# A change to a kernel

A Trainium2 kernel in raw Bass. Each change is traced through the code before it is run; then its result is given, and at the end why.

## The inputs

From the reference program:

~~~python
D_MODEL = 1024
BATCH = 1
SEQ = 512
DEPTH = 2
CHUNK = 64
N_EVEN = (DEPTH + 1) // 2
N_ODD = DEPTH // 2
EPS = 1e-6
POOL_WIDTH = D_MODEL // 2
POOL_WINDOWS = (2, 4, 8, 16)
POOL_N_GROUPS = len(POOL_WINDOWS)
POOL_GROUP = POOL_WIDTH // POOL_N_GROUPS
ATT_HEAD_DIM = 64
ATT_HEADS = (D_MODEL // 2) // ATT_HEAD_DIM
ATT_WIDTH = ATT_HEADS * ATT_HEAD_DIM
ATT_PREV_CHUNKS = 8
REL_CLIP = 256
MIX_IN = POOL_WIDTH + 3 * ATT_WIDTH
MIX_OUT = POOL_WIDTH + ATT_WIDTH
SSM_EXPAND = 2
SSM_D_INNER = SSM_EXPAND * D_MODEL
SSM_HEAD_DIM = 64
SSM_HEADS = SSM_D_INNER // SSM_HEAD_DIM
SSM_GROUPS = 8
SSM_HEADS_PER_GROUP = SSM_HEADS // SSM_GROUPS
SSM_D_STATE = 128
SSM_D_CONV = 4
SSM_CONV_DIM = SSM_D_INNER + 2 * SSM_GROUPS * SSM_D_STATE
SSM_IN = SSM_D_INNER + SSM_CONV_DIM + SSM_HEADS
DT_MIN = 0.001
DT_MAX = 0.1
MOE_GROUPS = 4
MOE_EXPERTS_PER_GROUP = 8
MOE_EXPERTS = MOE_GROUPS * MOE_EXPERTS_PER_GROUP
MOE_TOP_K = 2
MOE_D_FF = D_MODEL // 8
CTX_LEN = 256
GRID_W = 64
def setup_inputs(seed=0):
    out = dict(first_inputs(seed))
    for name, value in second_inputs(seed + 1).items():
        if name != "x":
            out[name + "_2"] = value
    return out
def setup_inputs(seed=0):
    import zlib
    import numpy as np
    out = dict(_drawn_inputs(seed))
    spreads = {}
    factors = {'rel_bias': 3.024,
     'ssm_conv_b': 3.513,
     'moe_b_group': 4.255,
     'moe_b_expert': 4.02,
     'cf_conv_b_2': 8.0,
     'cf_ln_b_2': 8.0,
     'att_sink_2': 8.0}
    for name, (base, spread) in spreads.items():
        noise = np.random.default_rng([zlib.crc32(name.encode()), seed]).standard_normal(out[name].shape)
        drawn = base * np.exp(spread * noise) if base else spread * noise
        out[name] = jnp.asarray(drawn.astype(out[name].dtype))
    for name, factor in factors.items():
        out[name] = (out[name] * factor).astype(out[name].dtype)
    return out
~~~

## The kernel

This version passes the check below. Parts that the changes do not touch are left out, as marked.

~~~python
from contextlib import ExitStack, contextmanager
import concourse.bass as bass
from concourse import mybir
F32 = mybir.dt.float32
ALU = mybir.AluOpType
ACT = mybir.ActivationFunctionType
AX = mybir.AxisListType.X
P = 128
S = 512
L = 256
D = 1024
KD = D // P
EPS = 1e-6
RING = 8
RING2 = 6
BANKS = 8
EXPERTS = 32
LANES = 64
STATIC = EXPERTS // 2
SPARE = (2 * S) // LANES // 2
STEPS = STATIC + SPARE
assert 2 * SPARE * LANES >= 2 * S
# ... lines 23 to 29 stand in the diff
CO = S + 15
VEC_ROWS = [
    ("c", 8), ("norm1_w", 16), ("norm2_w", 16), ("final_norm_w", 8), ("pool_scale", 4), ("c_2", 8),
    ("c_ctx_2", 8), ("norm_w_2", 16), ("final_norm_w_2", 8), ("ssm_norm_w", 16), ("ssm_D", 16), ("pad0", 4),
    ("ada_b", 96), ("cf_conv_b_2", 8), ("cf_ln_w_2", 8), ("cf_ln_b_2", 8), ("ret_gn_w_2", 8),
# ... lines 35 to 44 left out
CONST_COLS = [("ident", P), ("causal", P), ("window", 3 * P), ("rank", 8), ("inv_count", 64), ("sel", 8),
              ("rot", P), ("cos", S), ("sin", S),
              ("dplus", 896), ("dminus", 896), ("to_end", S), ("to_start", S),
              ("prefix", 32), ("thresholds", 7), ("block_no", 2 * SPARE), ("pair_less", 8), ("block_start", STEPS + 1), ("lane", P),
# ... lines 49 to 56 left out
assert CONST_COLS[-9][0] == "prefix"
CONST1_W = CONST["rot"][0]
class Count:
    def __init__(self, eng, key, sems, old, new):
        self.eng, self.key, self.sems, self.old, self.new = eng, key, sems, old, new
        self.n, self.local = {}, {}
        self.loop_name, self.i, self.last = None, None, None
    def landing(self, key, name):
        return self._bump(key, 16, name)
    def step(self, name=None):
        return self._bump(self.key, 1, name)
# ... lines 68 to 70 left out
        at = (key, self.loop_name, book[key])
# ... lines 72 to 77 left out
    def _value(self, at, lag=0):
# ... lines 79 to 85 left out
    def at(self, name, lag=0):
        return self._value(self.old[name], lag) if self.old else 1
    def own(self):
        return self._value(self.last)
    def doer(self, name):
        return self.sems(self.old[name][0] if self.old else self.key)
# ... lines 92 to 103 left out
class Ring:
    def __init__(self, lane):
        self.lane, self.n, self.l, self.parts, self.cut = lane, 0, 0, [], None
    def next(self):
# ... lines 108 to 117 left out
        per = self.lane.old.get(("ring", loop), RING)
# ... lines 119 to 129 left out
    def leave(self, loop, count):
        self.lane.new[("ring", loop)] = self.l
        assert self.l % RING == 0
        self.parts.append((self.n, self.l, count, loop))
        self.n += self.l * count
def program(nc, a, out, upto, old, new):
    ctx = ExitStack()
    with ctx:
        def sb(name, shape, dt=F32):
            return ctx.enter_context(nc.sbuf_tensor(name, shape, dt))
        semaphores = {}
        def sems(key):
            if key not in semaphores:
                semaphores[key] = ctx.enter_context(nc.semaphore(key))
            return semaphores[key]
        xT = sb("xT", [P, KD, S])
        cT = sb("cT", [P, KD, L])
        hT = sb("hT", [P, KD, S + L])
        ring = sb("ring", [P, RING, KD, P])
        vec = sb("vec", [P, VT * P])
        const = sb("const", [P, CONST1_W])
        ones = sb("ones", [P, P])
        cols = sb("cols", [P, 640])
        square = sb("square", [P, 2, S + L])
        rstd = sb("rstd", [P, S + L])
        part_sum = sb("part_sum", [P, 2, 3 * P])
        by_sum = square[:, 0, :].rearrange("p (a n) -> p a n", n=P)
        w_sum = ring[:, RING2:RING, :, :].rearrange("p a k n -> p (a k) n")
        AW = 28672
        arena = sb("arena", [P, AW])
        MODW = AW - 1024
        quad_rows = arena[:, MODW:MODW + S]
        csilu = arena[:, MODW + S:MODW + 2 * S].rearrange("p (v k n) -> p v k n", v=2, k=KD)
        craw = arena[:, MODW - 2 * D:MODW].rearrange("p (t n) -> p t n", t=2)
        psum = ctx.enter_context(nc.psum_tensor("psum", [P, BANKS, S], F32))
        h_dram = [nc.dram_tensor(f"h_dram_{l}", [S, D], F32).ap() for l in range(2)]
# ... lines 166 to 171 stand in the diff
            sems("tensor_done"), sems("scalar_done"), sems("vector_done"), sems("gpsimd_done"))
        vraw_landed, const_landed, xraw_landed, craw_landed = sems("vraw"), sems("const"), sems("xraw"), sems("craw")
        ident_landed = sems("ident_in")
        pool_w_landed, dtb_landed, A_log_landed = sems("pool_w"), sems("dtb"), sems("A_log")
        rw_landed, rb_landed, small_landed = sems("rw"), sems("rb"), sems("small")
        rope_landed, tabs_landed = sems("rope"), sems("tabs")
        acs_out_landed, result_landed = sems("acs_out"), sems("result")
        route_c_landed, h_rows_stored = sems("route_c"), sems("h_rows_stored")
# ... lines 180 to 186 stand in the diff
        bias_landed = [sems(f"bias_{i}") for i in range(2)]
        def V(name, j=0, n=1):
            r = VEC[name] + j
            return vec[:, r:r + n]
        def C(name, lo=0, n=None):
# ... lines 192 to 194 left out
        def col(name, j=0, n=1, rows=P):
            o, w = col_at[name]
            assert j + n <= w
# ... lines 198 to 205 left out
        assert _o <= 640
        class Arena:
            def __init__(self, at=0, end=AW):
                self.at, self.end = at, end
            def take(self, *shape):
                n = 1
                for s in shape:
                    n *= s
                v = arena[:, self.at:self.at + n]
                self.at += n
                assert self.at <= self.end, (self.at, self.end)
                if len(shape) == 2:
                    v = v.rearrange("p (a b) -> p a b", b=shape[1])
                if len(shape) == 3:
                    v = v.rearrange("p (a b c) -> p a b c", b=shape[1], c=shape[2])
                return v
# ... lines 222 to 228 left out
        res = hT[:, :, :].rearrange("p a b -> p (a b)")
        def hT_res(t):
            return res[:, D * t:D * (t + 1)]
# ... lines 232 to 235 left out
        xraw = m0.take(4, D)
# ... lines 237 to 246 left out
        win = [arena[:, win_at + (S + 16) * i:win_at + (S + 16) * (i + 1)] for i in range(2)]
        mE = Arena()
        rows = mE.take(DEEP, D)
        y_rows = mE.take(DEEP, D)
        at_T = mE.at
        rowsT = mE.take(2, 8, P)
        h_tok = arena[:, 0:4 * D].rearrange("p (a b) -> p a b", b=D)
        y_tok = [h_tok, arena[:, 4 * D:8 * D].rearrange("p (a b) -> p a b", b=D)]
        at_e = mE.at
        e_t = mE.take(2, P)
        e_u = mE.take(2, P)
        hid = mE.take(2, P)
        hidT = mE.take(2, P)
        mW = Arena(at=at_T, end=at_e)
        in_lane = mW.take(8, P)
        slot_of = mW.take(S)
        over = mW.take(S)
        mW = Arena(at=at_e, end=mE.at)
# ... lines 265 to 270 stand in the diff
        in_one = mE.take(8, STEPS)
        in_block = mE.take(8, STEPS)
        in_weight = mE.take(8, STEPS)
# ... lines 274 to 280 stand in the diff
        rt = mE.take(4, 36)
        r1 = mE.take(4, 36)
        r2 = mE.take(4, 36)
        r3 = mE.take(4, 36)
        r4 = mE.take(4, 36)
        rs_ = mE.take(12, 4)
# ... lines 287 to 301 stand in the diff
        mM = Arena(end=MODW)
        yT = mM.take(16, S)
        g_x = mM.take(2, 2, S)
        g_bc = mM.take(2, S)
        g_cb = mM.take(1280)
# ... lines 307 to 312 left out
        def spare(i):
            return hT[:, 2 * i:2 * i + 2, S:S + L]
        def halves(row):
            return row.rearrange("p (a b) -> p a b", a=2)
        g_z = [spare(0), spare(1)]
        g_t = [spare(2), spare(3)]
# ... lines 319 to 329 left out
        br_free = arena[:, 4 * CW:8 * CW]
        t_at = AW - 3 * 4 * 3 * P
        T_sum = arena[:, t_at:AW].rearrange("p (t k n) -> p t k n", t=3, k=4)
# ... lines 333 to 339 left out
        v_raw = arena[:, mQ.at - 5 * S:mQ.at - 5 * S + S + L]
# ... lines 341 to 343 left out
        rope = arena[:, rope_at:rope_at + P + 2 * S]
# ... lines 345 to 383 left out
        BY_ORDER = (3, 0, 1, 2)
# ... lines 385 to 433 left out
        def jobname(*x):
            return ("job",) + x
# ... lines 436 to 459 left out
        def _(eng):
            pe = Count(eng, "tensor_done", sems, old, new)
            slots = Ring(pe)
            held = {}
            st = {"j": 0, "l": 0, "names": []}
            def job(*name):
                name = jobname(*name)
                if pe.loop_name is None:
                    b = st["j"] % BANKS
                    st["j"] += 1
                    if b in held:
                        eng.wait_ge(pe.doer(("free",) + held[b]), pe.at(("free",) + held[b]))
# ... lines 472 to 485 left out
            def take(name=None):
                slot, use, _, _ = slots.next()
                if name is not None:
                    new[("slot", name)] = slot
                    new[("use", name)] = use
                eng.wait_ge(weights_landed[slot], pe.at(("landed",) + use))
                return ring[:, slot], ("freed",) + use
# ... lines 493 to 612 left out
            def moe(l):
# ... lines 614 to 619 left out
                def token_rows(t):
                    for half in range(2):
                        b, full = job("h_tok", l, t, half)
                        for j in range(4):
                            mm = nc.tensor.transpose(b[:, j * P:(j + 1) * P], hT[:, 4 * half + j, t * P:(t + 1) * P], C("ident"))
# ... lines 625 to 652 left out
                for q in range(8):
                    mm = nc.tensor.matmul(b[:, 0:STEPS], in_lane[:, q, :], in_block[:, q, :], start=(q == 0), stop=(q == 7))
# ... lines 655 to 657 left out
                for q in range(8):
                    mm = nc.tensor.matmul(b[:, 0:STEPS], in_lane[:, q, :], in_weight[:, q, :], start=(q == 0), stop=(q == 7))
# ... lines 660 to 666 left out
                            mm = nc.tensor.transpose(b[:, j * P:(j + 1) * P], rows[:, i % DEEP, k * P:(k + 1) * P], C("ident"))
                        mm.then_inc(tensor_done, pe.step([full, ("rows_used", l, i)]))
                def up(i):
                    s = ORDER[i]
                    for h in range(2):
# ... lines 672 to 678 stand in the diff
                        for h in range(2):
                            mm = nc.tensor.matmul(b[LANES * h:LANES * h + LANES, 0:2 * P], rowsT[:, i % 2, k, LANES * h:LANES * h + LANES],
                                                  step_weights(s, h, 2 * P * k, 2 * P),
                                                  start=(k == 0), stop=(k == KD - 1), skip_group_check=True)
                    mm.then_inc(tensor_done, pe.step(full))
# ... lines 684 to 687 left out
                def down(i):
                    s = ORDER[i]
                    eng.wait_ge(scalar_done, pe.at(("hidT", l, i)))
                    for n in range(2):
                        b, full = job("y", l, i, n)
                        for h in range(2):
                            w0 = 2 * D + S * n
                            mm = nc.tensor.matmul(b[LANES * h:LANES * h + LANES, :], hidT[:, i % 2, LANES * h:LANES * h + LANES],
                                                  step_weights(s, h, w0, S), start=True, stop=True, skip_group_check=True)
                        mm.then_inc(tensor_done, pe.step([full] + ([("step_done", l, s)] if n else [])))
# ... lines 698 to 700 left out
                for i in range(STEPS):
                    if i + 1 < STEPS:
                        up(i + 1)
                    hid_T(i)
                    if i + 2 < STEPS:
# ... lines 706 to 718 left out
            for c in range(16):
                if c in QUAD_INA:
                    quad_part(*QUAD_INA[c])
                linear(("inA", c), lambda k: hT[:, k, :], ready="n1_0" if c == 0 else None)
# ... lines 723 to 737 left out
            def scoresA(h):
                po, c = 64 * (h % 2), h // 2
                eng.wait_ge(scalar_done, pe.at(("qkA", c)))
                eng.wait_ge(scalar_done, pe.at(("qkA", 4 + c)))
                for t in range(4):
                    b, full = job("scA", h, t)
                    n = P * (t + 1)
                    nc.tensor.matmul(b[:, 0:n], qk[po:po + 64, c, t * P:(t + 1) * P],
                                            qk[po:po + 64, 4 + c, 0:n], start=True, stop=True).then_inc(tensor_done, pe.step(full))
# ... lines 747 to 752 left out
            for h in range(8):
# ... lines 754 to 766 left out
                po = 64 * (h % 2)
# ... lines 768 to 884 left out
            if stage_on(6):
                eng.wait_ge(small_landed, pe.at("small"))
                for l in range(2 if upto > 6 else 1):
# ... lines 888 to 937 left out
                    def att_scores(n, j, z=()):
                        for hh in range(4):
# ... lines 940 to 943 left out
                            po, c = 64 * (h % 2), h // 2
# ... lines 945 to 952 left out
                            nc.tensor.matmul(b[:, 0:L], ql, kd[po:po + 64, j, S:S + L], start=True, stop=True).then_inc(tensor_done, pe.step(full))
# ... lines 954 to 1073 left out
        def _(eng):
            sp = Count(eng, "sync_none", sems, old, new)
            slots = Ring(sp)
            outstanding = {}
            def put(src, dst=None):
                slot, use, before, lag = slots.next()
                if before is not None:
                    eng.wait_ge(tensor_done, sp.at(("freed",) + before, lag=lag))
                to = ring[:, slot] if dst is None else dst(ring[:, slot])
                eng.dma_start(to, src).then_inc(weights_landed[slot], sp.landing(f"weights_{slot}", ("landed",) + use))
            eng.dma_start(const[:, 0:P], a["consts"][:, 0:P]).then_inc(ident_landed, sp.landing("ident_in", "ident"))
            eng.dma_start(vraw, a["vecs"].rearrange("(t p) n -> p t n", p=P)).then_inc(vraw_landed, sp.landing("vraw", "vraw"))
            eng.dma_start(xraw, a["x"].rearrange("b (t p) n -> p (b t) n", p=P)).then_inc(xraw_landed, sp.landing("xraw", "xraw"))
# ... lines 1087 to 1090 left out
            eng.dma_start(const[:, P:], a["consts"][:, P:CONST1_W]).then_inc(const_landed, sp.landing("const", "const"))
# ... lines 1092 to 1094 left out
            for i, c in enumerate(IN_A):
# ... lines 1096 to 1098 left out
                if i == 4:
                    eng.dma_start(craw, a["ctx_2"].rearrange("b (t p) n -> p (b t) n", p=P)).then_inc(craw_landed, sp.landing("craw", "craw"))
# ... lines 1101 to 1104 left out
            def moe(l):
                for e in range(EXPERTS):
                    if e >= HELD:
                        eng.wait_ge(tensor_done, sp.at(("step_done", l, (e - HELD) // 2)))
                    elif e < 2:
                        if e == 0:
# ... lines 1111 to 1130 stand in the diff
                for q in range(4):
                    eng.dma_start(y_tok[0][:, :, 2 * P * q:2 * P * q + 2 * P], y_quarter(l, 0, q)).then_inc(y_back_landed[q], 16)
            if stage_on(2):
                moe(0)
            if stage_on(3):
# ... lines 1136 to 1148 left out
            if stage_on(6):
                for l in range(2 if upto > 6 else 1):
# ... lines 1151 to 1155 left out
                    for one, two in pairs(l):
                        for col_ in (one, two):
# ... lines 1158 to 1160 left out
                            elif col_[0] == "gate":
                                put(block8(w, COL["gates"] + D * col_[3] + P * col_[2]))
                            elif col_[0] == "out2":
# ... lines 1164 to 1166 left out
            for t in range(4):
                eng.wait_ge(scalar_done, sp.at(("res_c", t)))
                eng.dma_start(out[0, t * P:(t + 1) * P, :], hT_res(t)).then_inc(result_landed, sp.landing("result", ("result", t)))
            eng.wait_ge(result_landed, sp.at(("result", 3)))
        @block.scalar
        def _(eng):
            ac = Count(eng, "scalar_done", sems, old, new)
# ... lines 1174 to 1185 left out
                eng.wait_ge(tensor_done, ac.at(("full",) + j))
# ... lines 1187 to 1191 left out
                eng.wait_ge(tensor_done, ac.at(("full",) + j))
# ... lines 1193 to 1216 left out
                    eng.wait_ge(tensor_done, ac.at(("full",) + j))
# ... lines 1218 to 1223 left out
            eng.dma_start(pool_w, a["pool_w"][0].rearrange("g c d -> c g d")).then_inc(pool_w_landed, ac.landing("pool_w", "pool_w"))
            eng.dma_start(col("dtb", rows=32), a["ssm_dt_bias"].rearrange("o h -> h o")).then_inc(dtb_landed, ac.landing("dtb", "dtb"))
            eng.dma_start(col("negA", rows=32), a["ssm_A_log"].rearrange("o h -> h o")).then_inc(A_log_landed, ac.landing("A_log", "A_log"))
            def bias_load(h):
# ... lines 1228 to 1231 left out
                for lo, n in ((0, S - 64), (64, S)):
                    eng.dma_start(bias_s[lo:lo + 64, h % 2, 0:n], a["rel_tiles"][h, lo:lo + 64, 0:n]).then_inc(bias_landed[h % 2], ac.landing(f"bias_{h % 2}", ("biasA", h)))
            def router_load(l):
                eng.dma_start(rw, a["w_router"][l].rearrange("(k p) n -> p k n", p=P)).then_inc(rw_landed, ac.landing("rw", ("rw", l)))
                eng.dma_start(route_c, a["consts"][:, CONST_W - ROUTE_W:CONST_W]).then_inc(route_c_landed, 16)
                eng.dma_start(rb[0:36, :], a["small"][0:1, 36 * l:36 * l + 36].rearrange("o n -> n o")).then_inc(rb_landed, ac.landing("rb", ("rb", l)))
# ... lines 1238 to 1246 left out
            def quad_out(q):
                if q:
                    eng.wait_ge(tensor_done, ac.at(("full",) + jobname("turn", q - 1)))
# ... lines 1250 to 1268 left out
                eng.wait_ge(tensor_done, ac.at(("full",) + j))
# ... lines 1270 to 1282 left out
            for h in range(8):
                for t in range(4):
                    j = jobname("ptA", h, t)
                    eng.wait_ge(tensor_done, ac.at(("full",) + j))
                    if h >= 1:
                        eng.wait_ge(tensor_done, ac.at(("full",) + jobname("oA", h - 1)))
# ... lines 1289 to 1292 left out
                po = 64 * (h % 2)
# ... lines 1294 to 1298 left out
            def moe(l):
                for t in range(4):
# ... lines 1301 to 1303 left out
                    eng.dma_start(h_dram[l][t * P:(t + 1) * P, :], h_tok[:, t, :]).then_inc(h_rows_stored, 16)
# ... lines 1305 to 1310 left out
                        eng.wait_ge(tensor_done, ac.at(("full",) + j))
# ... lines 1312 to 1327 left out
            if stage_on(3):
# ... lines 1329 to 1339 left out
                eng.dma_start(acs_dram, dtT[0:32, 1, :]).then_inc(acs_out_landed, ac.landing("acs_out", "acs_out"))
                def acs_load(h):
# ... lines 1342 to 1345 left out
                    eng.dma_start(acs_b[:, h % 2, :], acs_dram[h:h + 1, :].broadcast_to([P, S])).then_inc(acs_row_landed[h % 2], ac.landing(f"acs_row_{h % 2}", ("acs_row", h)))
# ... lines 1347 to 1357 left out
                    eng.wait_ge(tensor_done, ac.at(("full",) + j))
# ... lines 1359 to 1373 left out
                        eng.wait_ge(tensor_done, ac.at(("full",) + j))
# ... lines 1375 to 1404 left out
                eng.wait_ge(tensor_done, ac.at(("full",) + j))
# ... lines 1406 to 1420 left out
                eng.wait_ge(tensor_done, ac.at(("full",) + j))
# ... lines 1422 to 1428 left out
            if stage_on(6):
# ... lines 1430 to 1465 left out
                    eng.wait_ge(tensor_done, ac.at(("full",) + j))
                    copy(halved(dst, 0, nb), flat(bank(j), nb)).then_inc(scalar_done, ac.step([("free",) + j, name + ("0",)]))
                for l in range(2 if upto > 6 else 1):
# ... lines 1469 to 1474 left out
                    for c in range(4):
# ... lines 1476 to 1482 left out
                            eng.wait_ge(tensor_done, ac.at(("full",) + j))
                            act(cu[:, c % 2, 15 + o:15 + o + w], bank(j)[:, 0:w], ACT.Tanh, scale=0.5).then_inc(scalar_done, ac.step([("free",) + j, ("cf_t", l, c, tag)]))
                        for n, q in ATT_AFTER[c]:
                            to, name = {"att_k": (k_raw, ("k_raw", l)), "att_v": (v_raw, ("v_raw", l)),
# ... lines 1487 to 1506 left out
                            eng.wait_ge(tensor_done, ac.at(("full",) + j))
# ... lines 1508 to 1518 left out
                            eng.wait_ge(tensor_done, ac.at(("full",) + jobname("av", l, *rounds[r - 1])))
# ... lines 1520 to 1527 left out
                                eng.wait_ge(tensor_done, ac.at(("full",) + jn))
# ... lines 1529 to 1533 left out
                        eng.wait_ge(tensor_done, ac.at(("full",) + jn))
# ... lines 1535 to 1642 left out
        def _(eng):
            ve = Count(eng, "vector_done", sems, old, new)
            v = nc.vector
            def ts(out_, in0, s1, s2=None, op0=ALU.mult, op1=None):
                if op1 is None:
                    return v.tensor_scalar(out_, in0, s1, None, op0)
                return v.tensor_scalar(out_, in0, s1, s2, op0, op1)
# ... lines 1650 to 1663 left out
            def w_sums(a, b):
                wa, wb = landed(a), landed(b)
                last = before_sums(a)
                kd_, to = depth(a), sum_tile(a)
# ... lines 1668 to 1673 left out
            def w_sum_4(a, b):
                slot = old.get(("slot", a), 0)
                last = before_sums(a)
                kd_, to = depth(a), sum_tile(a)
# ... lines 1678 to 1681 left out
            def combine(a, b, mid=None):
# ... lines 1683 to 1689 left out
                to = flat(bank(ja0), nb) if dst is None else halved(dst, 0, nb)
# ... lines 1691 to 1699 left out
                to = flat(bank(jb1), nb) if dst_b is None else halved(dst_b, 1, nb)
# ... lines 1701 to 1703 left out
                to = flat(bank(ja1), nb) if dst is None else halved(dst, 1, nb)
# ... lines 1705 to 1721 left out
            def modulated(name, w, scale, shift, src, ctx_part=None):
# ... lines 1723 to 1728 left out
                for k in range(KD + 1):
                    if k < KD:
                        stt(hT[:, k, 0:S], src(k), col("A", k), rstd[:, 0:S]).then_inc(vector_done, ve.step([("hs", name, k)] + ([] if ctx_part else [("rstd_used", name)])))
                    if k >= 1:
                        eng.wait_ge(vector_done, ve.at(("hs", name, k - 1)))
                        ts(hT[:, k - 1, 0:S], hT[:, k - 1, 0:S], shift(k - 1), op0=ALU.add).then_inc(vector_done, ve.step(("h", name, k - 1)))
                if ctx_part:
                    modulated_ctx(name, ctx_part[1])
            def modulated_ctx(name, shift):
                eng.wait_ge(scalar_done, ve.at(("rstd", name, "c")))
                for k in range(KD + 1):
                    if k < KD:
                        stt(hT[:, k, S:S + L], cT[:, k, :], col("A2", k), rstd[:, S:S + L]).then_inc(vector_done, ve.step([("hcs", name, k), ("rstd_used", name)]))
                    if k >= 1:
                        eng.wait_ge(vector_done, ve.at(("hcs", name, k - 1)))
                        ts(hT[:, k - 1, S:S + L], hT[:, k - 1, S:S + L], shift(k - 1), op0=ALU.add).then_inc(vector_done, ve.step(("hc", name, k - 1)))
# ... lines 1745 to 1751 left out
            for i, nm in enumerate(("c", "c_2", "c_ctx_2")):
                eng.wait_ge(scalar_done, ve.at(("tanh_c", i)))
                ts(col("ctmp", 8 * i, 8), col("ctmp", 8 * i, 8), 0.5, 0.5, ALU.mult, ALU.add).then_inc(vector_done, ve.step())
# ... lines 1755 to 1757 left out
            ts(col("Dh", 0, 16), V("ssm_D", 0, 16), 0.5).then_inc(vector_done, ve.step())
            ts(col("nwh", 0, 16), V("ssm_norm_w", 0, 16), 0.5).then_inc(vector_done, ve.step())
            eng.wait_ge(tensor_done, ve.at(("full",) + jobname("xT", KD - 1)))
# ... lines 1761 to 1791 left out
            def pool_out():
                for g in range(4):
                    b, free = full("poolA", g)
                    ts(aT[:, g, :], b, V("pool_scale", g)).then_inc(vector_done, ve.step([free, ("aoutA", g)]))
            def smA(h):
                eng.wait_ge(bias_landed[h % 2], ve.at(("biasA", h)))
                for t in range(4):
                    b, free = full("scA", h, t)
                    n = P * (t + 1)
                    if h >= 2:
                        eng.wait_ge(tensor_done, ve.at(("full",) + jobname("ptA", h - 2, t)))
# ... lines 1803 to 1806 left out
            def nrA(h):
# ... lines 1808 to 1811 left out
                for t in range(4):
                    pr = prob[h % 2][t][:, 0:P * (t + 1)]
                    ts(pr, pr, col("stat", 32 + t)).then_inc(vector_done, ve.step(("probA", h, t)))
# ... lines 1815 to 1840 left out
            def route(l):
                b, free = full("route", l)
                eng.wait_ge(rb_landed, ve.at(("rb", l)))
                ts(logitT[0:36, :], b[0:36, :], rb[0:36, :], op0=ALU.add).then_inc(vector_done, ve.step([free, ("biased", l)]))
# ... lines 1845 to 1854 left out
                ts(r1[:, :, 4:8], r1[:, :, 0:4], 0.0, op0=ALU.is_equal).then_inc(vector_done, ve.step())
# ... lines 1856 to 1903 left out
                ts(over[0:32, :], pos[0:32, :], float(LANES), op0=ALU.is_gt).then_inc(vector_done, ve.step())
# ... lines 1905 to 1912 left out
                ts(e_col[0:32, 3:4], e_col[0:32, 3:4], float(LANES), R("spare_slot", 32), ALU.mult, ALU.add).then_inc(vector_done, ve.step())
# ... lines 1914 to 1916 left out
                ts(slot_of[0:32, :], over[0:32, :], R("first_slot", 32), op0=ALU.add).then_inc(vector_done, ve.step(("slot_of", l)))
                ts(spare_t[0:32, 0, :], R("block_no", 32), e_col[0:32, 2:3], op0=ALU.is_ge).then_inc(vector_done, ve.step(("ended", l)))
# ... lines 1919 to 1925 left out
                tt(passed[:, :, :], place[:, 0, :].unsqueeze(2).broadcast_to([P, 8, STEPS + 1]),
                   R("block_start").unsqueeze(1).broadcast_to([P, 8, STEPS + 1]), ALU.is_ge).then_inc(vector_done, ve.step())
                eng.wait_ge(vector_done, ve.own())
                red(place[:, 1, :], passed[:, :, :], ALU.add).then_inc(vector_done, ve.step())
                tt(in_one[:, :, :], passed[:, :, 0:STEPS], passed[:, :, 1:STEPS + 1], ALU.subtract).then_inc(vector_done, ve.step())
                eng.wait_ge(vector_done, ve.own())
                ts(place[:, 2, :], place[:, 1, :], -float(P), float(P), ALU.mult, ALU.add).then_inc(vector_done, ve.step())
                tt(in_block[:, :, :], in_one[:, :, :], R("pair_less").unsqueeze(2).broadcast_to([P, 8, STEPS]), ALU.mult).then_inc(vector_done, ve.step(("in_block", l)))
# ... lines 1934 to 1939 left out
                ts(block_t[:, 1, :], b[:, 0:STEPS], float(NO_PAIR), op0=ALU.add).then_inc(vector_done, ve.step(free))
                eng.wait_ge(vector_done, ve.own())
                ts(block_t[:, 2, :], block_t[:, 1, :], float(S), -float(S), ALU.is_ge, ALU.mult).then_inc(vector_done, ve.step())
# ... lines 1943 to 1948 left out
                ts(spare_t[:, 1, :], b[:, 0:2 * SPARE], float(P), R("row_no"), ALU.mult, ALU.add).then_inc(vector_done, ve.step(free))
# ... lines 1950 to 1954 left out
                ts(rs_[:, 6, :], rs_[:, 4, :], 1.0, op0=ALU.add).then_inc(vector_done, ve.step())
                eng.wait_ge(vector_done, ve.own())
                tt(rs_[:, 7, :], rs_[:, 5, :], rs_[:, 6, :], ALU.mult).then_inc(vector_done, ve.step())
                eng.wait_ge(vector_done, ve.own())
                v.reciprocal(rs_[:, 8, :], rs_[:, 7, :]).then_inc(vector_done, ve.step())
                eng.wait_ge(vector_done, ve.own())
                tt(rs_[:, 9, :], rs_[:, 8, :], rs_[:, 4, :], ALU.mult).then_inc(vector_done, ve.step())
# ... lines 1962 to 1968 stand in the diff
                def hidden(i):
                    s = ORDER[i]
                    eng.wait_ge(scalar_done, ve.at(("e_t", l, i)))
                    b, free = full("up", l, i)
                    eng.wait_ge(vector_done, ve.own())
                    stt(e_u[:, i % 2, :], e_t[:, i % 2, :], 1.0, b[:, 0:P], ALU.add, ALU.mult).then_inc(vector_done, ve.step())
                    eng.wait_ge(vector_done, ve.own())
                    stt(hid[:, i % 2, :], e_u[:, i % 2, :], w_slot[:, s:s + 1], b[:, P:2 * P], ALU.mult, ALU.mult).then_inc(vector_done, ve.step([free, ("hid", l, i)]))
                hidden(0)
                for i in range(STEPS):
                    if i + 1 < STEPS:
# ... lines 1980 to 1997 left out
            if stage_on(3):
# ... lines 1999 to 2001 left out
                ts(dtT[0:32, 0, :], b[0:32, :], col("dtb", rows=32), op0=ALU.add).then_inc(vector_done, ve.step([free, "dt_v"]))
# ... lines 2003 to 2007 left out
                ts(dtT[0:32, 1, :], dtT[0:32, 0, :], col("negA", rows=32), -1.0, ALU.mult, ALU.mult).then_inc(vector_done, ve.step())
# ... lines 2009 to 2012 left out
                def conv_tap(g, n, tap):
                    b, free = full("ssm", g, n, "x")
                    dst, chunk = ssm_dst(g, n), ssm_chunk(g, n)
                    if tap == 3:
                        if n in ("B", "C") and g >= 1:
                            eng.wait_ge(tensor_done, ve.at(("full",) + jobname("cb", g - 1, 3)))
                        if n in ("x0", "x1") and g >= 2:
                            eng.wait_ge(vector_done, ve.at(("yd", g - 2, int(n[1]))))
                        ts(dst, b, V("ssm_conv_w", 96 + chunk), V("ssm_conv_b", chunk), ALU.mult, ALU.add).then_inc(vector_done, ve.step(("tap", g, n, 3)))
# ... lines 2022 to 2083 left out
                ts(dtTok[:, :, 0:32], bv[:, :, 0:32], 0.5).then_inc(vector_done, ve.step())
# ... lines 2085 to 2146 left out
            if stage_on(5):
# ... lines 2148 to 2155 left out
                for k in range(KD + 1):
                    if k < KD:
                        stt(hT[:, k, 0:S], xT[:, k, :], col("A", k), rstd[:, 0:S]).then_inc(vector_done, ve.step([("hs", name, k), ("rstd_used", name)]))
                    if k >= 1:
                        eng.wait_ge(vector_done, ve.at(("hs", name, k - 1)))
                        ts(hT[:, k - 1, 0:S], hT[:, k - 1, 0:S], M2(0, k - 1), op0=ALU.add).then_inc(vector_done, ve.step(("h", name, k - 1)))
# ... lines 2162 to 2164 left out
            if stage_on(6):
# ... lines 2166 to 2170 left out
                ts(col("lgm", 0, 16), col("lg", 0, 16), -float(P)).then_inc(vector_done, ve.step())
                ts(col("lgp", 0, 16), col("lg", 0, 16), float(P)).then_inc(vector_done, ve.step())
                ts(col("hlb", 0, 8), V("cf_ln_b_2", 0, 8), 0.5).then_inc(vector_done, ve.step())
# ... lines 2174 to 2189 left out
                for l in range(2 if upto > 6 else 1):
# ... lines 2191 to 2208 left out
                    def conv(c, k0=0, k1=32):
                        acc = br[:, 8 + c, 0:w_]
                        for k in range(k0, min(k1, 32)):
                            eng.wait_ge(vector_done, ve.own())
                            if k == 0:
                                ts(acc, cu[:, c % 2, 0:w_], cw(0, c)).then_inc(vector_done, ve.step())
                            elif k < 31:
                                stt(acc, cu[:, c % 2, k:k + w_], cw(k, c), acc, ALU.mult, ALU.add).then_inc(vector_done, ve.step(("cu_free", l, c + 2) if k == 30 else None))
                            else:
                                ts(acc, acc, 0.5, V("cf_conv_b_2", 4 * l + c), ALU.mult, ALU.add).then_inc(vector_done, ve.step(("cf_conv", l, c)))
# ... lines 2219 to 2243 left out
                    def att_max(r, n, j):
# ... lines 2245 to 2251 left out
                                eng.wait_ge(tensor_done, ve.at(("full",) + jobname("pt2", l, 4 * pj + hh, pn, "x")))
# ... lines 2253 to 2264 left out
                        ts(col("stat", 32 * q + 4, 4), col("stat", 32 * q, 4), -1.0).then_inc(vector_done, ve.step())
                        tt(col("stat", 32 * q + 12, 4), sink, col("stat", 32 * q, 4), ALU.subtract).then_inc(vector_done, ve.step(("nm2", l, n, j)))
                    def att_norm(r, n, j):
# ... lines 2268 to 2274 left out
                        for hh in range(4):
                            pr = pr2[q][:, hh, 0:w]
                            ts(pr, pr, col("stat", 32 * q + 20 + hh)).then_inc(vector_done, ve.step(("pr2", l, n, 4 * j + hh)))
# ... lines 2278 to 2291 left out
                    eng.wait_ge(tensor_done, ve.at(("full",) + jobname("pt2", l, 7, x_tiles(l)[-1], "x")))
# ... lines 2293 to 2298 left out
                    if l == 0:
                        eng.wait_ge(tensor_done, ve.at(("full",) + jobname("att_z", l, 0, "x0")))
# ... lines 2301 to 2310 left out
                    def decay(h):
# ... lines 2312 to 2314 left out
                        ts(dstrip, dminus, col("lg", lb)).then_inc(vector_done, ve.step())
# ... lines 2316 to 2338 left out
                    def sc_conv(c):
# ... lines 2340 to 2347 left out
                        ts(y, sc_u[:, c % 2, 0:w_], wv(0)).then_inc(vector_done, ve.step())
# ... lines 2349 to 2411 left out
                    for c in range(4):
                        t_ = br[:, 8 + c, 0:w_]
                        eng.wait_ge(scalar_done, ve.at(("cf_tt", l, c)))
                        ts(t_, t_, -1.0, V("cf_ln_b_2", 4 * l + c), ALU.mult, ALU.add).then_inc(vector_done, ve.step())
# ... lines 2416 to 2423 left out
                    for vv in range(2):
                        ts(col("hg", 8 * vv, 8), M2(2, 0, 8, vv), 0.5).then_inc(vector_done, ve.step())
# ... lines 2426 to 2436 left out
                    def branch_sums(i):
                        at = lambda k0, h: br[:, 4 * i + k0:4 * i + k0 + 2, 0:2 * nbl * P].rearrange("p k (b h n) -> p h k b n", h=2, n=P)[:, h]
                        to = lambda j: T_by[:, j, :, 0:nbl * P].rearrange("p k (b n) -> p k b n", n=P)
# ... lines 2440 to 2442 left out
                        tt(to(0), at(0, 1), at(0, 0), ALU.subtract).then_inc(vector_done, ve.step())
                        eng.wait_ge(vector_done, ve.own())
                        tt(to(1), at(2, 1), to(0), ALU.subtract).then_inc(vector_done, ve.step(("T2", ("by", i), l)))
                        tt(at(0, 1), at(2, 1), at(0, 1), ALU.subtract).then_inc(vector_done, ve.step(("T3", ("by", i), l)))
                        eng.wait_ge(vector_done, ve.own())
                        tt(to(2), at(2, 0), to(1), ALU.subtract).then_inc(vector_done, ve.step(("T4", ("by", i), l)))
# ... lines 2449 to 2451 left out
                    for i in BY_ORDER:
                        branch_sums(i)
                        for c in (0, 2, 4, 6):
# ... lines 2455 to 2461 left out
                            for cc in (c, c + 1):
                                m = n + cc - c
                                eng.wait_ge(scalar_done, ve.at(("mt", l, m)))
                                for tag in "01" if cc == c else "10":
                                    b, free = full("by", l, cc, i, tag)
                                    gate_ = halved(mt[:, m % 4, :], int(tag), nbl)
                                    to = halved(mrg[:, cc, :], int(tag), nbl) if i == BY_ORDER[0] else gate_
                                    stt(to, gate_, 1.0, flat(b, nbl), ALU.add, ALU.mult).then_inc(vector_done, ve.step([free, ("mt_used", l, m)]))
# ... lines 2470 to 2500 left out
        def _(eng):
            po = Count(eng, "gpsimd_done", sems, old, new)
            g = nc.gpsimd
            def moe(l):
                token_limit, pair_limit, row_limit = eng.to_reg(S - 1), eng.to_reg(2 * S - 1), eng.to_reg(EXPERTS * P - 1)
                def fetch(i):
                    if i >= DEEP:
                        eng.wait_ge(tensor_done, po.at(("rows_used", l, i - DEEP)))
                    s, q = ORDER[i], i % DEEP
                    eng.indirect_dma_start(rows[:, q, :], None, h_dram[l],
# ... lines 2511 to 2525 stand in the diff
                    fetch(i)
                eng.wait_ge(vector_done, po.at(("spare_u", l)))
# ... lines 2528 to 2533 stand in the diff
                        fetch(i + DEEP + 2)
                    eng.wait_ge(vector_done, po.at(("y_rows", l, i)))
# ... lines 2536 to 2543 stand in the diff
                moe(1)
def host_constants():
    import numpy as np
    p = np.arange(P)[:, None]
# ... lines 2548 to 2577 left out
    t["spare_slot"] = STATIC * P - LANES - LANES * p
    t["row_no"] = p
    t["pair_less"] = p + P * np.arange(8)[None, :] - NO_PAIR
    t["block_start"] = np.broadcast_to(P * np.arange(STEPS + 1), (P, STEPS + 1))
# ... lines 2582 to 2594 left out
        elif n in ("cf_conv_w_2a", "cf_conv_w_2b"):
# ... lines 2596 to 2630 left out
~~~

## The check

Each version is built for the chip and then run in the instruction-level simulator with its race detector on. The run must end, and the outputs must be finite and agree with the reference within bounds. A version can fail by a data race, a semaphore race, a deadlock, NaN or inf, wrong values, a read of memory that it has not written, or a refusal by the build. The simulator fills memory that was never written with NaN and refuses most reads of bytes that still belong to an earlier tile.

## Change 1, to the kernel above

~~~diff
--- before.py
+++ after.py
@@ -23,7 +23,7 @@
 ORDER = [s for j in range(SPARE) for s in (2 * j, 2 * j + 1, STATIC + j)]
 assert sorted(ORDER) == list(range(STEPS))
 EW = 3 * KD * P
-HELD = 7
+HELD = 6
 DEEP = 3
 NO_PAIR = 8192
 CW = 783
@@ -166,6 +166,7 @@
         y_dram = [nc.dram_tensor(f"y_dram_{l}", [2 * S, D], F32).ap() for l in range(2)]
         U32 = mybir.dt.uint32
         pair_u = sb("pair_u", [P, 2, STEPS], U32)
+        w_slot = sb("w_slot", [P, STEPS])[:, :]
         spare_u = sb("spare_u", [P, 2 * SPARE], U32)
         acs_dram = nc.dram_tensor("acs_dram", [32, S], F32).ap()
         tensor_done, scalar_done, vector_done, gpsimd_done = (
@@ -180,7 +181,7 @@
         rows_landed = [sems(f"rows_{i}") for i in range(DEEP)]
         y_stored = [sems(f"y_stored_{i}") for i in range(DEEP)]
         expert_landed = [sems(f"expert_{i}") for i in range(HELD)]
-        spare_landed = [sems(f"spare_{i}") for i in range(2)]
+        spare_landed = [sems(f"spare_{i}") for i in range(4)]
         y_back_landed = [sems(f"y_back_{i}") for i in range(4)]
         weights_landed = [sems(f"weights_{i}") for i in range(RING)]
         acs_row_landed = [sems(f"acs_row_{i}") for i in range(2)]
@@ -265,6 +266,7 @@
         scan_one = mW.take(S)
         pos = mW.take(S)
         logitT = scan_one
+        routed_at = mE.at
         route_c = mE.take(ROUTE_W)
         place = mE.take(3, 8)
         passed = mE.take(8, STEPS + 1)
@@ -274,7 +276,6 @@
         pick = mE.take(2, 4 * 32)
         block_t = mE.take(3, STEPS)
         spare_t = mE.take(2, 2 * SPARE)
-        w_slot = mE.take(STEPS)
         e_col = mE.take(16)
         rw = mE.take(8, 36)
         rb = mE.take(1)
@@ -287,15 +288,18 @@
         held_at = MODW - 5 * EW
         assert mE.at <= held_at
         in_thirds = lambda t: [t[:, 0:D], t[:, D:2 * D], t[:, 2 * D:3 * D]]
-        held = [in_thirds(arena[:, held_at + EW * i:held_at + EW * (i + 1)]) for i in (3, 4, 0, 1, 2)]
+        held = [in_thirds(arena[:, held_at + EW * i:held_at + EW * (i + 1)]) for i in (3, 4, 0, 1)]
         held.append([ring[:, i].rearrange("p k n -> p (k n)") for i in (RING2, RING2 + 1)]
                     + [square.rearrange("p a n -> p (a n)")[:, 0:D]])
         held.append([hT[:, 2 * i:2 * i + 2, 0:S] for i in range(3)])
-        spare_w = [ring[:, 3 * i:3 * i + 3, :, :].rearrange("p a k n -> p (a k n)") for i in range(2)]
+        assert routed_at + EW <= held_at
+        spare_tiles = [ring[:, 0:3].rearrange("p a k n -> p (a k n)"), ring[:, 3:6].rearrange("p a k n -> p (a k n)"),
+                       arena[:, routed_at:routed_at + EW], arena[:, held_at + 2 * EW:held_at + 3 * EW]]
+        spare_w = [in_thirds(t) for t in spare_tiles]
         def y_quarter(l, c, q):
             return y_dram[l][S * c:S * c + S, 2 * P * q:2 * P * q + 2 * P].rearrange("(t p) n -> p t n", p=P)
         def step_thirds(s, h):
-            return held[(2 * s + h) % HELD] if s < STATIC else in_thirds(spare_w[h])
+            return held[(2 * s + h) % HELD] if s < STATIC else spare_w[2 * (s % 2) + h]
         def step_weights(s, h, at, n):
             third, at = step_thirds(s, h)[at // D], at % D
             return third[:, at:at + n] if len(third.shape) == 2 else third[:, at // S, at % S:at % S + n]
@@ -672,7 +676,7 @@
                         if s < STATIC:
                             eng.wait_ge(expert_landed[(2 * s + h) % HELD], pe.at(("expert", l, 2 * s + h)))
                         else:
-                            eng.wait_ge(spare_landed[h], pe.at(("spare", l, s - STATIC, h)))
+                            eng.wait_ge(spare_landed[2 * (s % 2) + h], pe.at(("spare", l, s - STATIC, h)))
                     b, full = job("up", l, i)
                     eng.wait_ge(scalar_done, pe.at(("rowsT", l, i)))
                     for k in range(KD):
@@ -1111,20 +1115,20 @@
                             eng.wait_ge(tensor_done, sp.at(("full",) + jobname("cT", KD - 1)) if l == 0 else sp.at(("step_done", 0, ORDER[-1])))
                     elif e == 2:
                         eng.wait_ge(tensor_done, sp.at(("full",) + jobname("out" + "AM"[l], 0, "x")))
+                    elif e == 4:
+                        eng.wait_ge(tensor_done, sp.at(("full",) + jobname("route", l)))
                     elif e == 5:
-                        eng.wait_ge(tensor_done, sp.at(("full",) + jobname("route", l)))
-                    elif e == 6:
                         eng.wait_ge(tensor_done, sp.at(("full",) + jobname("h_tok", l, 3, 1)))
                     w = a[f"moe_w_{l}"][e]
                     to = held[e % HELD]
-                    if e % HELD < 5:
-                        i = (3, 4, 0, 1, 2)[e % HELD]
+                    if e % HELD < 4:
+                        i = (3, 4, 0, 1)[e % HELD]
                         eng.dma_start(arena[:, held_at + EW * i:held_at + EW * (i + 1)], w).then_inc(expert_landed[e % HELD], sp.landing(f"expert_{e % HELD}", ("expert", l, e)))
-                    elif e % HELD == 5:
-                        eng.dma_start(ring[:, RING2:RING2 + 2].rearrange("p s k n -> p (s k n)"), w[:, 0:2 * D]).then_inc(expert_landed[5], sp.landing("expert_5", None))
-                        eng.dma_start(to[2], w[:, 2 * D:3 * D]).then_inc(expert_landed[5], sp.landing("expert_5", ("expert", l, e)))
+                    elif e % HELD == 4:
+                        eng.dma_start(ring[:, RING2:RING2 + 2].rearrange("p s k n -> p (s k n)"), w[:, 0:2 * D]).then_inc(expert_landed[4], sp.landing("expert_4", None))
+                        eng.dma_start(to[2], w[:, 2 * D:3 * D]).then_inc(expert_landed[4], sp.landing("expert_4", ("expert", l, e)))
                     else:
-                        eng.dma_start(hT[:, 0:6, 0:S], w.rearrange("p (k n) -> p k n", n=S)).then_inc(expert_landed[6], sp.landing("expert_6", ("expert", l, e)))
+                        eng.dma_start(hT[:, 0:6, 0:S], w.rearrange("p (k n) -> p k n", n=S)).then_inc(expert_landed[5], sp.landing("expert_5", ("expert", l, e)))
                 eng.wait_ge(tensor_done, sp.at(("step_done", l, ORDER[-1])))
                 for i in range(STEPS - DEEP, STEPS):
                     eng.wait_ge(y_stored[i % DEEP], sp.at(("y_out", l, i)))
@@ -1962,7 +1966,7 @@
                 eng.wait_ge(vector_done, ve.own())
                 tt(in_weight[:, :, :], in_one[:, :, :], rs_[:, 8:10, :].rearrange("p a b -> p (a b)").unsqueeze(2).broadcast_to([P, 8, STEPS]), ALU.mult).then_inc(vector_done, ve.step(("in_weight", l)))
                 b, free = full("w_slots", l)
-                ts(w_slot, b[:, 0:STEPS], 0.5).then_inc(vector_done, ve.step(free))
+                ts(w_slot, b[:, 0:STEPS], 0.5).then_inc(vector_done, ve.step([free, ("w_slot", l)]))
             def moe(l):
                 route(l)
                 loop = f"moe{l}"
@@ -2511,15 +2515,19 @@
                                            bass.IndirectOffsetOnAxis(ap=pair_u[:, 0, s:s + 1], axis=0), bounds_check=token_limit,
                                            oob_is_err=False).then_inc(rows_landed[q], po.landing(f"rows_{q}", ("rows", l, i)))
                 def spare(j):
-                    if j:
-                        eng.wait_ge(tensor_done, po.at(("step_done", l, STATIC + j - 1)))
+                    if j >= 2:
+                        eng.wait_ge(tensor_done, po.at(("step_done", l, STATIC + j - 2)))
+                    elif j:
+                        eng.wait_ge(tensor_done, po.at(("full",) + jobname("h_tok", l, 3, 1)))
+                        eng.wait_ge(vector_done, po.at(("w_slot", l)))
                     else:
                         eng.wait_ge(tensor_done, po.at(("full",) + jobname("out" + "AM"[l], KD - 1, "x")))
                     for h in range(2):
-                        eng.indirect_dma_start(spare_w[h], None, a[f"moe_w_{l}"].rearrange("e p n -> (e p) n"),
+                        q = 2 * (j % 2) + h
+                        eng.indirect_dma_start(spare_tiles[q], None, a[f"moe_w_{l}"].rearrange("e p n -> (e p) n"),
                                                bass.IndirectOffsetOnAxis(ap=spare_u[:, 2 * j + h:2 * j + h + 1], axis=0),
                                                bounds_check=row_limit,
-                                               oob_is_err=False).then_inc(spare_landed[h], po.landing(f"spare_{h}", ("spare", l, j, h)))
+                                               oob_is_err=False).then_inc(spare_landed[q], po.landing(f"spare_{q}", ("spare", l, j, h)))
                 eng.wait_ge(h_rows_stored, 64 * (l + 1))
                 eng.wait_ge(vector_done, po.at(("token_u", l)))
                 for i in range(DEEP):
@@ -2528,6 +2536,7 @@
                 spare(0)
                 fetch(DEEP)
                 fetch(DEEP + 1)
+                spare(1)
                 for i in range(STEPS):
                     s, q = ORDER[i], i % DEEP
                     if i + DEEP + 2 < STEPS:
@@ -2536,8 +2545,8 @@
                     eng.indirect_dma_start(y_dram[l], bass.IndirectOffsetOnAxis(ap=pair_u[:, 1, s:s + 1], axis=0),
                                            y_rows[:, q, :], None, bounds_check=pair_limit,
                                            oob_is_err=False).then_inc(y_stored[q], po.landing(f"y_stored_{q}", ("y_out", l, i)))
-                    if s >= STATIC and s + 1 < STEPS:
-                        spare(s + 1 - STATIC)
+                    if s >= STATIC and s + 2 < STEPS:
+                        spare(s + 2 - STATIC)
             if stage_on(2):
                 moe(0)
             if stage_on(4):
~~~

### Trace

1. Hunks in order.
   - HELD goes 7→6.
   - `w_slot` leaves the arena for its own `sb` of [P, 24].
   - `spare_landed` goes from 2 to 4 semaphores.
   - `routed_at` marks the arena offset before `route_c`, and the `w_slot` take is removed.
   - `held` loses arena piece 2; `spare_tiles` holds two ring tiles, `arena[routed_at:+EW]`, and arena piece 2. `step_thirds` picks `spare_w[2*(s%2)+h]`.
   - The tensor wait uses `spare_landed[2*(s%2)+h]`.
   - Sync waits and destinations shift down by one for e = 4 and 5.
   - The `w_slot` write gets the name `("w_slot", l)`.
   - The gpsimd `spare(j)` gets a depth of two, with new waits; `spare(1)` moves before the loop, and the loop issues `spare(s+2-STATIC)`.

2. Sizes. SPARE = 1024/64/2 = 8, STATIC = 16, STEPS = 24, EW = 3072. MODW = 28672−1024 = 27648, so `held_at` = 27648−15360 = 12288. The `mE` takes before the mark are 3072 + 3072 + 2048 + 4·256 = 9216, so `routed_at + EW` = 12288. The new assert holds with equality. Spare tile 2 is columns 9216–12287, and tile 3 is 18432–21503.

3. Do the held tiles and tile 3 overlap? Slots 0..3 use pieces 3, 4, 0, 1; piece 2 belongs to tile 3 alone. Slot 4 is ring 6–7 plus `square`, and slot 5 is hT. The sync branches `< 4`, `== 4` and else match the list order. Ring tiles 0–2 and 3–5 stay clear of ring 6–7. No overlap.

4. Expert recycling. `step_thirds` gives slot (2s+h)%6, and sync waits `step_done (e-6)//2`: e=6 waits step 0, e=18 waits step 6, e=31 waits step 12, whose second expert is 25, also slot 1. `step_done` is set on the second y matmul, after both ups of that step, so all reads are over. Slots 4 and 5 on the first trip: e=4 waits for `route`, as ring 6–7 needed before; e=5 waits for `h_tok (3,1)`, as hT needed before. Both match the moved destinations.

5. Does the smaller depth deadlock? Tensor order is up(0), up(1), then down(i) after up(i+1). up(4) is s=3 and needs experts 6 and 7, which wait on step 0, done at i=0. In general up for s needs step s−3, and only one step is ahead of its down. No cycle.

6. Spare indexing. STATIC is even, so j%2 equals s%2: j=1 fills q=2,3 and s=17 reads q=2,3. The loop issues spare(2) at s=16 and spare(7) at s=21; at s=22, 24<24 is false. With 0 and 1 before the loop, all eight are issued once. spare(j≥2) waits for step STATIC+j−2, the last reader of the pair: spare(2) waits 16, spare(7) waits 21. Each semaphore has one transfer in flight, because the recycling wait follows a tensor wait on its full count. The doubled increment on `expert_landed[4]` is waited on only as the sum of both. Nothing ambiguous remains.

7. Does `spare(1)` block gpsimd? It waits for `h_tok` and `w_slot`, both produced before the step loop. Earlier in the queue, fetch(3) and fetch(4) wait on row transposes 0 and 1, which need only the first fetches. s=17 is needed at i=5, long after. No cycle appears.

8. Tile 2 lies over the routing scratch. Who still reads it? `w_slot` was the value needed through all steps, and it now has its own tensor. `pair_u` and `spare_u` are already separate. The `w_slot` write ends `route`, after `full("w_slots")`, so the matmuls reading `in_block` and `in_weight` are over. Its `vector_done` count covers every earlier vector increment. Scalar's router loads were consumed by that chain. e_t, e_u, hid and hidT end at 9216. The wait closes this.

9. Tile 3 before the first fill: old expert 4 followed the `out…, 0` wait. `h_tok` follows `out` on the tensor queue, so the new wait is at least as late. In layer 1 the same holds after `outM`.

10. After layer 0, SSM's `g_x`, `g_bc` and `g_cb` cover 8192–12543, over tile 2. SSM depends on the combined y, which sync reads back only after `step_done(ORDER[-1])`, so step 23's reads are over. The placement of `router_load(1)` is not printed; its targets lie within those SSM buffers, so it already has to follow SSM.

11. Does an unused spare block read unwritten bytes? `bounds_check=row_limit, oob_is_err=False` skips rows for expert number 32, so the tile would keep old contents. The ring always held weights; tile 2 has a tail beyond the scratch (roughly 11670–12287), and tile 3 no longer receives an expert. In layer 0 those bytes would then be what the arena held before, if anything; the attention phase's layout is left out. This matters only if layer 0 fills fewer than four of the sixteen blocks. `moe_b_group` scaled by 4.255 suggests concentrated routing: one dominant group alone would put about 128 pairs on each of eight experts, overflowing well past four 64-row blocks. Once filled, a tile keeps finite bytes. This is possible, not shown by the printed lines.

12. Legality. `w_slot` adds 96 bytes per partition and is sliced as before as a [P,1] scalar; `stt` still waits on `ve.own()` first. `spare_tiles[q]` is [P, 3072] like the old destination, while the thirds serve `step_weights` as 2-D slices. One net semaphore is added.

13. Weighing: the riskiest new access is the `spare(1)` write over routing scratch, closed by the wait on `("w_slot", l)` with `w_slot` moved out. The remaining doubt is a skipped first fill of tiles 2 and 3, which the printed lines do not establish. A pass is forecast.

Verdict before the run: it passes the check (chance of passing: 77 in 100).

### Result

The version produced NaN or inf.

~~~text
NonfiniteError: arena has 24576 nan elements, 75%
~~~

## Trying a fix

Step 11 found it. The message's 24576 at 75% implies a 32768-element arena operand, as the 128×256 weights in `up`; the message does not say which arena tile. Finite bytes must precede `spare(1)`'s skipped fill: clearing tiles 2 and 3 there keeps the skip.

~~~diff
--- before.py
+++ after.py
@@ -2521,4 +2521,7 @@
                         eng.wait_ge(tensor_done, po.at(("full",) + jobname("h_tok", l, 3, 1)))
                         eng.wait_ge(vector_done, po.at(("w_slot", l)))
+                        for t in spare_tiles[2:]:
+                            g.memset(t, 0.0).then_inc(gpsimd_done, po.step())
+                        eng.wait_ge(gpsimd_done, po.own())
                     else:
                         eng.wait_ge(tensor_done, po.at(("full",) + jobname("out" + "AM"[l], KD - 1, "x")))
~~~

Both arena tiles become zero after their old users finish and before either indirect load can start. A used block overwrites the zeros, and a skipped one multiplies by zero and stays finite. No space is added. The two increments are counted by `po`, and `own()` waits for both. The main risks are left-out `Count` code and a second fault in the reused regions; neither is visible in the printed lines, so a pass is likely. Chance of passing: 83 in 100.

The patched version passed the check.

The run confirms that defined bytes in both arena tiles end the NaN; the patched version was not run on a chip. The patch cures the fault and keeps the four tiles. The two loads of `spare(1)` and the queue behind them now wait for both clears. No run clears only one of the two tiles. Holding the row numbers within `row_limit` in `route` would be another place, but would load unused blocks.

## Why change 1 failed

The rule: a gather with `bounds_check=row_limit, oob_is_err=False` may write nothing, yet its reader runs. Before the change, `ring` slots 0 to 5 had already held layer weights. Change 1 sends every odd `j` to two arena tiles instead, and a skipped first fill left bytes there that nothing had made finite, which `up` then read.

On a chip the effect is unclear (not run): stale bytes need not be NaN, and fully unused steps should be dropped by `pair_limit`, but a half-used step goes through a shared transpose of `hid`.

The trace in hindsight. Step 11 found the mechanism, then set it aside on a guess that `moe_b_group`, scaled by 4.255, sends about 128 pairs to each of eight experts. Nothing printed gives that load. Routing spread evenly would put 1024/32 = 32 pairs on an expert, below `LANES = 64`, and would need no spare block.

The test should not have been how full the blocks are likely to be. `moe` always runs all `STEPS`, `spare(j)` may legally write nothing, and no line that change 1 adds initialises the new tiles. Those three printed facts leave the tiles dependent on data and earlier arena use, and the clears in the patched version remove that dependence.

The tail of tile 2 that step 11 names is not what the message counts: `up` reads only the first `2 * D` columns of a tile, here 9216 to 11263, and the tail is read by `down`, whose weight operand has 128×512 = 65536 elements. Step 13 then ranked the `w_slot` overlap, already closed by its wait, as the riskiest access and reduced the real fault to a remaining doubt.

To carry over. When the destination of a gather that may skip out-of-bounds rows moves to new memory, check what those bytes hold in the rows that it skips, and do not let a guess about the data's distribution close that question while the consumer reads the tile unconditionally.
